# Retimed slot schedule of the fused phase: wider offsets for steps, tail and routing, with the query and output projections split into smaller slot pieces

A Trainium2 kernel in raw Bass, reviewed for correctness before it was run.

## The reference

~~~python
import jax, jax.numpy as jnp
from jax import lax
import numpy as np
D_MODEL = 1024
BATCH = 1
SEQ = 1024
DEPTH = 1
DEC_BATCH = 1
DEC_SEQ = 32
PAST_LEN = 2048
CHUNK = 64
HEAD_DIM = 64
N_SB_HEADS = 8
N_SWA_HEADS = 8
N_SWA_KV_HEADS = 2
SWA_GROUP = N_SWA_HEADS // N_SWA_KV_HEADS
WINDOW = 128
N_BAND = WINDOW // CHUNK + 1
SB_BLOCK = 128
SB_WIDTH = N_SB_HEADS * HEAD_DIM
SWA_WIDTH = N_SWA_HEADS * HEAD_DIM
SWA_KV_WIDTH = N_SWA_KV_HEADS * HEAD_DIM
MIX_WIDTH = SB_WIDTH + SWA_WIDTH
IN_WIDTH = 3 * SB_WIDTH + SWA_WIDTH + 2 * SWA_KV_WIDTH
SPLITS = (SB_WIDTH, 2 * SB_WIDTH, 3 * SB_WIDTH, 3 * SB_WIDTH + SWA_WIDTH,
          3 * SB_WIDTH + SWA_WIDTH + SWA_KV_WIDTH)
N_KEYS = 128
N_EXPERTS = N_KEYS * N_KEYS
N_PEER_HEADS = 8
PEER_QUERY_DIM = 256
PEER_HALF = PEER_QUERY_DIM // 2
PEER_TOPK = 16
PEER_BLOCK = 128
RMS_EPS = 1e-6
kernel_name = 'stickbreak_swa_peer_streaming_step'
def rms_norm(x, g):
    xf = x.astype(jnp.float32)
    y = xf * lax.rsqrt(jnp.mean(xf * xf, axis=-1, keepdims=True) + RMS_EPS)
    return (y * g.astype(jnp.float32)).astype(x.dtype)
def alibi_slopes():
    h = np.arange(1, N_SWA_HEADS + 1, dtype=np.float32)
    slopes = (2.0 ** (-8.0 * h / N_SWA_HEADS)).astype(np.float32)
    return jnp.asarray(slopes).reshape(N_SWA_KV_HEADS, SWA_GROUP)
def project_heads(xn, w_in):
    b, t, _ = xn.shape
    p = xn @ w_in
    q_sb, k_sb, v_sb, q_sw, k_sw, v_sw = jnp.split(p, SPLITS, axis=-1)
    q_sb = q_sb.reshape(b, t, N_SB_HEADS, HEAD_DIM)
    k_sb = k_sb.reshape(b, t, N_SB_HEADS, HEAD_DIM)
    v_sb = v_sb.reshape(b, t, N_SB_HEADS, HEAD_DIM)
    q_sw = q_sw.reshape(b, t, N_SWA_KV_HEADS, SWA_GROUP, HEAD_DIM)
    k_sw = k_sw.reshape(b, t, N_SWA_KV_HEADS, HEAD_DIM)
    v_sw = v_sw.reshape(b, t, N_SWA_KV_HEADS, HEAD_DIM)
    return q_sb, k_sb, v_sb, q_sw, k_sw, v_sw
def stick_breaking(q, k, v, q_pos, k_pos):
    z = jnp.einsum('bqhd,bshd->bhqs', q, k).astype(jnp.float32) * (HEAD_DIM ** -0.5)
    visible = (k_pos[None, :] < q_pos[:, None])[None, None]
    log_keep = jnp.where(visible, jax.nn.log_sigmoid(-z), 0.0)
    between = lax.cumsum(log_keep, axis=3, reverse=True) - log_keep
    a = jnp.where(visible, jnp.exp(jax.nn.log_sigmoid(z) + between), 0.0)
    return jnp.einsum('bhqs,bshd->bqhd', a.astype(v.dtype), v)
def sb_prompt(q, k, v):
    s = q.shape[1]
    outs = []
    for i in range(s // SB_BLOCK):
        lo, hi = i * SB_BLOCK, (i + 1) * SB_BLOCK
        outs.append(stick_breaking(q[:, lo:hi], k[:, :hi], v[:, :hi],
                                   jnp.arange(lo, hi), jnp.arange(hi)))
    return jnp.concatenate(outs, axis=1)
def sink_window_attention(q, k, v, q_pos, k_pos, slopes, sinks):
    s = jnp.einsum('bnqkgd,bnskd->bnkgqs', q, k).astype(jnp.float32) * (HEAD_DIM ** -0.5)
    dist = jnp.abs(q_pos[:, :, None] - k_pos[:, None, :]).astype(jnp.float32)
    s = s - slopes[None, None, :, :, None, None] * dist[None, :, None, None, :, :]
    s = jnp.where((k_pos >= 0)[None, :, None, None, None, :], s, -jnp.inf)
    sink = sinks.astype(jnp.float32).reshape(N_SWA_KV_HEADS, SWA_GROUP)[None, None, :, :, None, None]
    m = jnp.maximum(jnp.max(s, axis=-1, keepdims=True), sink)
    p = jnp.exp(s - m)
    w = p / (jnp.sum(p, axis=-1, keepdims=True) + jnp.exp(sink - m))
    return jnp.einsum('bnkgqs,bnskd->bnqkgd', w.astype(v.dtype), v)
def swa_prompt(q, k, v, slopes, sinks):
    b, s = q.shape[:2]
    nc = s // CHUNK
    qc = q.reshape(b, nc, CHUNK, N_SWA_KV_HEADS, SWA_GROUP, HEAD_DIM)
    pad = ((0, 0), (WINDOW, 0), (0, 0), (0, 0))
    kc = jnp.pad(k, pad).reshape(b, nc + N_BAND - 1, CHUNK, N_SWA_KV_HEADS, HEAD_DIM)
    vc = jnp.pad(v, pad).reshape(b, nc + N_BAND - 1, CHUNK, N_SWA_KV_HEADS, HEAD_DIM)
    kb = jnp.concatenate([kc[:, j:j + nc] for j in range(N_BAND)], axis=2)
    vb = jnp.concatenate([vc[:, j:j + nc] for j in range(N_BAND)], axis=2)
    q_pos = jnp.arange(s).reshape(nc, CHUNK)
    k_pos = (jnp.arange(nc) * CHUNK)[:, None] - WINDOW + jnp.arange(N_BAND * CHUNK)[None, :]
    o = sink_window_attention(qc, kb, vb, q_pos, k_pos, slopes, sinks)
    return o.reshape(b, s, SWA_WIDTH)
def swa_sample(q, kb, vb, past, slopes, sinks):
    b, t = q.shape[:2]
    q_pos = past + jnp.arange(t)
    k_pos = past - WINDOW + jnp.arange(WINDOW + t)
    o = sink_window_attention(q[:, None], kb[:, None], vb[:, None], q_pos[None], k_pos[None], slopes, sinks)
    return o.reshape(b, t, SWA_WIDTH)
def peer_ffn(x, w_q, keys_1, keys_2, u, v):
    lead = x.shape[:-1]
    xt = x.reshape(-1, D_MODEL)
    t = xt.shape[0]
    q = (xt @ w_q).reshape(t, N_PEER_HEADS, 2, PEER_HALF)
    s1 = jnp.einsum('thd,nd->thn', q[:, :, 0], keys_1).astype(jnp.float32)
    s2 = jnp.einsum('thd,nd->thn', q[:, :, 1], keys_2).astype(jnp.float32)
    v1, i1 = lax.top_k(s1, PEER_TOPK)
    v2, i2 = lax.top_k(s2, PEER_TOPK)
    cand = (v1[..., :, None] + v2[..., None, :]).reshape(t, N_PEER_HEADS, PEER_TOPK * PEER_TOPK)
    cidx = (i1[..., :, None] * N_KEYS + i2[..., None, :]).reshape(t, N_PEER_HEADS, PEER_TOPK * PEER_TOPK)
    best, pos = lax.top_k(cand, PEER_TOPK)
    idx = jnp.take_along_axis(cidx, pos, axis=-1)
    gate = jax.nn.softmax(best, axis=-1).astype(x.dtype)
    npad = (-t) % PEER_BLOCK
    xb = jnp.pad(xt, ((0, npad), (0, 0))).reshape(-1, PEER_BLOCK, D_MODEL)
    ib = jnp.pad(idx, ((0, npad), (0, 0), (0, 0))).reshape(-1, PEER_BLOCK, N_PEER_HEADS, PEER_TOPK)
    gb = jnp.pad(gate, ((0, npad), (0, 0), (0, 0))).reshape(-1, PEER_BLOCK, N_PEER_HEADS, PEER_TOPK)
    def expert_block(args):
        xs, ids, gs = args
        hid = jax.nn.gelu(jnp.einsum('thkd,td->thk', u[ids], xs), approximate=False)
        return jnp.einsum('thk,thkd->td', gs * hid, v[ids])
    y = lax.map(expert_block, (xb, ib, gb)).reshape(-1, D_MODEL)[:t]
    return y.reshape(*lead, D_MODEL)
def block_tail(x, o_sb, o_sw, g_sb, g_sw, w_out, g_ffn, w_q, keys_1, keys_2, u, v):
    b, t = x.shape[:2]
    merged = jnp.concatenate([rms_norm(o_sb.reshape(b, t, SB_WIDTH), g_sb),
                              rms_norm(o_sw.reshape(b, t, SWA_WIDTH), g_sw)], axis=-1)
    h = x + merged @ w_out
    return h + peer_ffn(rms_norm(h, g_ffn), w_q, keys_1, keys_2, u, v)
def setup_inputs(seed: int = 0) -> dict:
    key = jax.random.key(seed)
    ks = jax.random.split(key, 20)
    def nrm(k, shape, scale):
        return jax.random.normal(k, shape, jnp.float32) * scale
    return {
        'x_prompt': nrm(ks[0], (BATCH, SEQ, D_MODEL), 1.0),
        'x_sample': nrm(ks[1], (DEC_BATCH, DEC_SEQ, D_MODEL), 1.0),
        'cache_sb_k': nrm(ks[2], (DEPTH, DEC_BATCH, PAST_LEN, N_SB_HEADS, HEAD_DIM), 1.0),
        'cache_sb_v': nrm(ks[3], (DEPTH, DEC_BATCH, PAST_LEN, N_SB_HEADS, HEAD_DIM), 1.0),
        'cache_swa_k': nrm(ks[4], (DEPTH, DEC_BATCH, WINDOW, N_SWA_KV_HEADS, HEAD_DIM), 1.0),
        'cache_swa_v': nrm(ks[5], (DEPTH, DEC_BATCH, WINDOW, N_SWA_KV_HEADS, HEAD_DIM), 1.0),
        'norm_mix': 1.0 + nrm(ks[6], (DEPTH, D_MODEL), 0.1),
        'w_in': nrm(ks[7], (DEPTH, D_MODEL, IN_WIDTH), D_MODEL ** -0.5),
        'swa_sinks': nrm(ks[8], (DEPTH, N_SWA_HEADS), 1.0),
        'norm_sb_out': 1.0 + nrm(ks[9], (DEPTH, SB_WIDTH), 0.1),
        'norm_swa_out': 1.0 + nrm(ks[10], (DEPTH, SWA_WIDTH), 0.1),
        'w_out': nrm(ks[11], (DEPTH, MIX_WIDTH, D_MODEL), MIX_WIDTH ** -0.5),
        'norm_ffn': 1.0 + nrm(ks[12], (DEPTH, D_MODEL), 0.1),
        'w_peer_q': nrm(ks[13], (DEPTH, D_MODEL, N_PEER_HEADS * PEER_QUERY_DIM), D_MODEL ** -0.5),
        'peer_keys_1': nrm(ks[14], (DEPTH, N_KEYS, PEER_HALF), PEER_HALF ** -0.5),
        'peer_keys_2': nrm(ks[15], (DEPTH, N_KEYS, PEER_HALF), PEER_HALF ** -0.5),
        'peer_u': nrm(ks[16], (DEPTH, N_EXPERTS, D_MODEL), D_MODEL ** -0.5),
        'peer_v': nrm(ks[17], (DEPTH, N_EXPERTS, D_MODEL), 0.5),
        'norm_final': 1.0 + nrm(ks[18], (D_MODEL,), 0.1),
    }
def reference(x_prompt, x_sample, cache_sb_k, cache_sb_v, cache_swa_k, cache_swa_v,
              norm_mix, w_in, swa_sinks, norm_sb_out, norm_swa_out, w_out, norm_ffn,
              w_peer_q, peer_keys_1, peer_keys_2, peer_u, peer_v, norm_final):
    slopes = alibi_slopes()
    past = cache_sb_k.shape[2]
    xp, xs = x_prompt, x_sample
    p_sb_k, p_sb_v, p_sw_k, p_sw_v = [], [], [], []
    s_sb_k, s_sb_v, s_sw_k, s_sw_v = [], [], [], []
    for l in range(DEPTH):
        q_sb, k_sb, v_sb, q_sw, k_sw, v_sw = project_heads(rms_norm(xp, norm_mix[l]), w_in[l])
        o_sb = sb_prompt(q_sb, k_sb, v_sb)
        o_sw = swa_prompt(q_sw, k_sw, v_sw, slopes, swa_sinks[l])
        xp = block_tail(xp, o_sb, o_sw, norm_sb_out[l], norm_swa_out[l], w_out[l], norm_ffn[l],
                        w_peer_q[l], peer_keys_1[l], peer_keys_2[l], peer_u[l], peer_v[l])
        p_sb_k.append(k_sb)
        p_sb_v.append(v_sb)
        p_sw_k.append(k_sw[:, -WINDOW:])
        p_sw_v.append(v_sw[:, -WINDOW:])
        t = xs.shape[1]
        q_sb, k_sb, v_sb, q_sw, k_sw, v_sw = project_heads(rms_norm(xs, norm_mix[l]), w_in[l])
        k_all = jnp.concatenate([cache_sb_k[l], k_sb], axis=1)
        v_all = jnp.concatenate([cache_sb_v[l], v_sb], axis=1)
        o_sb = stick_breaking(q_sb, k_all, v_all, past + jnp.arange(t), jnp.arange(past + t))
        kw = jnp.concatenate([cache_swa_k[l], k_sw], axis=1)
        vw = jnp.concatenate([cache_swa_v[l], v_sw], axis=1)
        o_sw = swa_sample(q_sw, kw, vw, past, slopes, swa_sinks[l])
        xs = block_tail(xs, o_sb, o_sw, norm_sb_out[l], norm_swa_out[l], w_out[l], norm_ffn[l],
                        w_peer_q[l], peer_keys_1[l], peer_keys_2[l], peer_u[l], peer_v[l])
        s_sb_k.append(k_sb)
        s_sb_v.append(v_sb)
        s_sw_k.append(kw[:, -WINDOW:])
        s_sw_v.append(vw[:, -WINDOW:])
    y_prompt = rms_norm(xp, norm_final)
    y_sample = rms_norm(xs, norm_final)
    return (y_prompt, y_sample,
            jnp.stack(p_sb_k), jnp.stack(p_sb_v), jnp.stack(p_sw_k), jnp.stack(p_sw_v),
            jnp.stack(s_sb_k), jnp.stack(s_sb_v), jnp.stack(s_sw_k), jnp.stack(s_sw_v))
_drawn_inputs = setup_inputs
def setup_inputs(seed=0):
    import zlib
    import numpy as np
    out = dict(_drawn_inputs(seed))
    spreads = {}
    factors = {}
    for name, (base, spread) in spreads.items():
        noise = np.random.default_rng([zlib.crc32(name.encode()), seed]).standard_normal(out[name].shape)
        drawn = base * np.exp(spread * noise) if base else spread * noise
        out[name] = __import__('jax').numpy.asarray(drawn.astype(out[name].dtype))
    for name, factor in factors.items():
        out[name] = (out[name] * factor).astype(out[name].dtype)
    return out
~~~

## The kernel before

This version passed the check below.

Parts that the change does not touch are left out, as marked.

~~~python
from contextlib import ExitStack
import numpy as np
import concourse.bass as bass
from concourse import mybir
ALU = mybir.AluOpType
ACT = mybir.ActivationFunctionType
AXX = mybir.AxisListType.X
F32 = mybir.dt.float32
U32 = mybir.dt.uint32
P = 128
DM = 1024
DK = DM // P
SEQ = 1024
NT = SEQ // P
TS = 32
TOK = SEQ + TS
PAST = 2048
HD = 64
NH = 8
SBW = NH * HD
WIN = 128
CHUNK = 64
KVW = 2 * HD
INW = 3 * SBW + SBW + 2 * KVW
C_QSB, C_KV, C_QSW, C_KVSW, C_END = 0, 4, 12, 16, 18
NATW = 2 * SBW + 2 * KVW
PH = 8
TOPK = 16
NKEY = 128
QH = 128
EPS = 1e-6
SCALE = HD ** -0.5
MASKED = -1e30
FAR = 1e32
LOWEST = -3.0e38
RING = 7
COPIES = P // TS
PART = TOPK // COPIES
def constants():
# ... lines 40 to 42 left out
    c = {
# ... lines 44 to 48 left out
        "iota": np.tile(np.concatenate([s[:TOPK] * TOPK, s[:TOPK]]).astype(np.float32), (P, 1)),
# ... lines 50 to 56 left out
    c["fold"] = np.tile(np.eye(TS, dtype=np.float32), (P // TS, 1))
# ... lines 58 to 73 left out
def projection_phase(nc, io, w_q, w_out, s_w_late):
    with ExitStack() as ctx:
        sb = lambda name, shape: ctx.enter_context(nc.sbuf_tensor(name, shape, F32))
        ps = lambda name, shape: ctx.enter_context(nc.psum_tensor(name, shape, F32))
        sem = lambda name: ctx.enter_context(nc.semaphore(name))
# ... lines 79 to 130 left out
        def _(sp):
            sp.dma_start(ident[:], io["ident"]).then_inc(s_const, 16)
            sp.dma_start(g_mix[:], io["norm_mix"].rearrange("o (k p) -> p (o k)", p=P),
                         allow_slow_non_contiguous=True).then_inc(s_const, 16)
            for t in range(NT + 1):
                if t >= 4:
# ... lines 137 to 139 left out
            def load_w(c, s):
                src = io["w_in"].rearrange("(k p) n -> p k n", p=P)[:, :, bass.ds(c * P, P)]
                sp.dma_start(w[:, s, :, :], src).then_inc(s_w[s], 16)
            load_w(0, 0)
            load_w(1, 1)
# ... lines 145 to 151 left out
        def _(act):
# ... lines 153 to 162 left out
            def evacuate(c, s, pair, kv, lo):
                act.wait_ge(s_mm, c + 1)
                act.wait_ge(s_st[s], pair * 16)
                act.wait_ge(s_tr, {C_QSB: 2, C_QSW: 10, C_KVSW: 10}[lo] if kv is None or lo == C_KVSW else kv + 1)
                scale = SCALE if kv is None else 1.0
                nc.scalar.activation(stage[:, s, 0:512], acc[s][:, 0:512], ACT.Copy, scale=scale)
# ... lines 169 to 172 left out
        def _(dve):
# ... lines 174 to 193 left out
            def evacuate(c, s, pair, kv, lo):
                dve.wait_ge(s_mm, c + 1)
                dve.wait_ge(s_st[s], pair * 16)
                dve.wait_ge(s_tr, {C_QSB: 2, C_QSW: 10, C_KVSW: 10}[lo] if kv is None or lo == C_KVSW else kv + 1)
                nc.vector.tensor_scalar(stage[:, s, 512:1024], acc[s][:, 512:1024],
                                        SCALE if kv is None else 1.0, None, ALU.mult).then_inc(s_evD, 1)
            def natural(c, s, pair, kv, lo):
                if kv is None:
# ... lines 202 to 208 left out
        def _(pe):
# ... lines 210 to 219 left out
            pe.wait_ge(s_xnT, 2 + NT + 1)
            def project(c, s, pair, kv, lo):
                pe.wait_ge(s_w[s], (pair + 1) * 16)
                pe.wait_ge(s_evA, c + 1)
                pe.wait_ge(s_evD, c + 1)
# ... lines 225 to 234 left out
            def turn_natural(c, s, pair, kv, lo):
# ... lines 236 to 240 left out
                for t in range(NT):
                    nc.tensor.transpose(turn[:, t * P:(t + 1) * P], stage[:, s, t * P:(t + 1) * P], ident[:])
                nc.tensor.transpose(acc[s][0:TS, 1152:1280], stage[:, s, SEQ:TOK], ident[:]).then_inc(s_tr, 1)
            columns(pe, [project, turn_natural])
        @block.gpsimd
        def _(pool):
            def store(c, s, pair, kv, lo):
                pool.wait_ge(s_evA, c + 3)
                pool.wait_ge(s_evD, c + 3)
                pool.dma_start(io["projT"][c, :, :], stage[:, s, :]).then_inc(s_st[s], 16)
            def store_natural(c, s, pair, kv, lo):
                if kv is None:
                    return
                pool.wait_ge(s_nat, kv + 1)
                col = bass.ds(kv * P, P)
                pool.dma_start(io["nat"][0:SEQ, col].rearrange("(t p) n -> p t n", p=P),
                               nat[:, s, 0:NT, :]).then_inc(s_ns[s], 16)
                pool.dma_start(io["nat"][SEQ:TOK, col], nat[0:TS, s, NT, :]).then_inc(s_ns[s], 16)
            columns(pool, [store, store_natural])
            for s in range(2):
                pool.wait_ge(s_st[s], C_END // 2 * 16)
                pool.wait_ge(s_ns[s], NATW // P // 2 * 32)
def blocks_of(t):
    return t + 1 if t < NT else 1 + PAST // P
def steps_of(t):
    return 2 * blocks_of(t) if t < NT else blocks_of(t)
STEP0 = [sum(steps_of(a) for a in range(t)) for t in range(NT + 2)]
def route_slot(t, head):
    return 4 * head - 22 if t == 0 else t * P - 54 + 9 * head
def tail_slot(t):
    return route_slot(t, 0) - 23
def window_slot(t, w):
    return tail_slot(t) - 20 + 4 * w
def step_slot(t, e):
    return window_slot(t, 0) - 2 - 4 * (steps_of(t) - e)
FIRST_SLOT = step_slot(0, 0) - 8
GATHERS = (NT + 1) * P - 3 * TS
LAST_SLOT = GATHERS + 24
STEP_AT = {step_slot(t, e): (t, e) for t in range(NT + 1) for e in range(steps_of(t))}
WINDOW_AT = {window_slot(t, w): (t, w) for t in range(NT + 1) for w in range(4)}
TAIL_AT = {tail_slot(t): t for t in range(NT + 1)}
ROUTE_AT = {route_slot(t, head): (t, head) for t in range(NT + 1) for head in range(PH)}
GROUP_AT = {(g + 1) * TS: g for g in range(GATHERS // TS)}
X_AT = {TS * (g - 1) + 2 * b if g else 2 * b - 18: (g, b) for g in range(GATHERS // TS) for b in range(2)}
FINISH_AT = {min((t + 1) * P, GATHERS): t for t in range(NT + 1)}
def fused_phase(nc, io, w_q, w_out, s_w):
    with ExitStack() as ctx:
        def sb(name, shape, dt=F32):
            return ctx.enter_context(nc.sbuf_tensor("f_" + name, shape, dt))
        ps = lambda name, shape: ctx.enter_context(nc.psum_tensor("f_" + name, shape, F32))
        sem = lambda name: ctx.enter_context(nc.semaphore("f_" + name))
# ... lines 292 to 298 left out
        sinks = sb("sinks", [P, NH])
        g_out = sb("g_out", [P, DK])
        g_ffn = sb("g_ffn", [P, DK])
        g_final = sb("g_final", [P, DM])
        keysT = sb("keysT", [P, 2, NKEY])
# ... lines 304 to 356 left out
        S = {n: sem(n) for n in names}
        S_UV = [sem(f"uv{i}") for i in range(RING)]
        S_Q = [sem(f"q_pad{i}") for i in range(2)]
        S_K = [sem(f"kT{i}") for i in range(2)]
        S_V = [sem(f"v{i}") for i in range(2)]
# ... lines 362 to 386 left out
        def _(sync):
# ... lines 388 to 392 left out
            for dst, g in ((g_out[:, 0:4], "norm_sb_out"), (g_out[:, 4:8], "norm_swa_out"), (g_ffn[:], "norm_ffn")):
                sync.dma_start(dst, io[g].rearrange("o (k p) -> p (o k)", p=P),
                               allow_slow_non_contiguous=True).then_inc(S["const"], 16)
            sync.dma_start(g_final[:], io["norm_final"].partition_broadcast(P)).then_inc(S["const"], 16)
            for f in range(2):
# ... lines 398 to 500 left out
            for n in range(FIRST_SLOT, LAST_SLOT):
                if (at := STEP_AT.get(n + 6)) and at[1] == 0:
                    load_step_q(at[0])
                if (at := STEP_AT.get(n + 6)) and at[0] < NT:
                    load_k(*at)
                if (at := STEP_AT.get(n + 3)) and at[0] == NT:
                    load_k(*at)
                if (at := STEP_AT.get(n)) and at[0] < NT:
                    load_v(*at)
                if (at := STEP_AT.get(n - 4)) and at[0] == NT:
                    load_v(*at)
                if (at := STEP_AT.get(n - 1)):
                    t, e = at
                    if t < NT and e == t:
                        load_window_q(t, 0, e + 1)
                    if e == steps_of(t) - 1:
                        for f in range(2 if t == NT else 1):
                            load_window_q(t, 1 - f, e + 1)
                        load_kw(t)
                if (at := STEP_AT.get(n - 5)) and at[1] == steps_of(at[0]) - 1:
                    load_window(at[0])
                if (t := TAIL_AT.get(n - 7)) is not None:
                    load_x(t)
                if (t := TAIL_AT.get(n - 15)) is not None:
                    store_h(t)
                if TAIL_AT.get(n - 19) == 0:
                    load_h(0)
                if (t := FINISH_AT.get(n - 16)) is not None:
                    store_y(t)
                    if t < NT:
                        load_h(t + 1)
                if 8 <= n < 8 + 2 * len(copies) and n % 2 == 0:
                    dst, src = copies[n // 2 - 4]
                    sync.dma_start(dst, src).then_inc(S["copies"], 16)
            sync.wait_ge(S["copies"], 160)
            sync.wait_ge(S["y_stored"], (NT + 1) * 16)
        @block.gpsimd
        def _(pool):
            nc.gpsimd.memset(q_pad[:], 0.0).then_inc(S["zeroed"], 1)
            hold(pool, S["const"], 14 * 16)
            def routed_by(tick):
                g, t, j, head, _ = expert_of(4 * tick)
                return t * PH + head + 1
            def spread_gates(tick):
                g, t, j, head, _ = expert_of(4 * tick)
                if tick >= 4:
                    pool.wait_ge(S["diag"], (tick - 3) * 2)
                full = [P, PART, TS]
                nc.gpsimd.tensor_tensor(gate_fold[:, tick % 4, :, :], fold[:].unsqueeze(1).broadcast_to(full),
                                        gates[:, t % 2, head, j * PART:(j + 1) * PART].unsqueeze(2).broadcast_to(full),
                                        ALU.mult).then_inc(S["gate_fold"], 1)
            hold(pool, S["routed"], 1)
            spread_gates(0)
            for n in range(GATHERS):
                g, t, j, head, rank = expert_of(n)
                if rank == 0:
                    hold(pool, S["routed"], t * PH + head + 1)
                if rank == 3 and n + 1 < GATHERS:
                    hold(pool, S["routed"], routed_by(n // 4 + 1))
# ... lines 560 to 567 left out
        def _(act):
# ... lines 569 to 612 left out
            def window_turned(t, w):
# ... lines 614 to 622 left out
                last.then_inc(S["pTe"], 1)
            def merged_squares(t):
                rows = rows_of(t)
                act.wait_ge(S["msw"], t + 1)
                nc.scalar.activation(work[0:rows, 2 * 512:3 * 512], o_sb[0:rows, :], ACT.Square, accum_out=stat[0:rows, 0, 0:1])
                nc.scalar.activation(work[0:rows, 3 * 512:4 * 512], merged[0:rows, 512:1024], ACT.Square,
                                     accum_out=stat[0:rows, 0, 1:2]).then_inc(S["ssq"], 1)
            def merged_guess(t):
                rows = rows_of(t)
                act.wait_ge(S["mean2"], t + 1)
                log_table()
                rsqrt_guess(nc, act, stat[0:rows, 1, :], stat[0:rows, 2, :], stat[0:rows, 3, :]).then_inc(S["guess2"], 1)
            def merged_scale(t):
                rows = rows_of(t)
                act.wait_ge(S["mB"], t + 1)
                nc.scalar.activation(merged[0:rows, 0:512], o_sb[0:rows, :], ACT.Copy,
                                     scale=stat[0:rows, 5, 0:1]).then_inc(S["mA"], 1)
            def h_square(t):
                rows = rows_of(t)
                act.wait_ge(S["h"], t + 1)
                nc.scalar.activation(xn[0:rows, :], merged[0:rows, :], ACT.Square,
                                     accum_out=stat[0:rows, 0, 0:1]).then_inc(S["ssh"], 1)
            def h_guess(t):
                rows = rows_of(t)
                act.wait_ge(S["meanh"], t + 1)
                log_table()
                rsqrt_guess(nc, act, stat[0:rows, 1, 0:1], stat[0:rows, 2, 0:1],
                            stat[0:rows, 3, 0:1]).then_inc(S["guessh"], 1)
            def xn_turned(t):
                act.wait_ge(S["tx"], t + 1)
                if t:
                    act.wait_ge(S["q"], t * PH)
                    act.wait_ge(S["x_mm"], 8 * t)
                for k in range(DK):
# ... lines 657 to 660 left out
                    last = nc.scalar.activation(out, turned, ACT.Copy, scale=g_ffn[:, k:k + 1])
                last.then_inc(S["xTe"], 1)
            def copy_x(g, b):
                act.wait_ge(S["x_mm"], 2 * g + b + 1)
                if g >= 2:
                    act.wait_ge(S["dot"], (g - 1) * TS)
                nc.scalar.activation(x_rep[:, g % 2, b * 512:(b + 1) * 512], o_sw[:], ACT.Copy).then_inc(S["x_rep"], 1)
            def copy_q(r):
                act.wait_ge(S["q"], r + 1)
                if r:
                    act.wait_ge(S["qt"], r)
                nc.scalar.activation(q[:], q_ps[:, 0:2 * QH], ACT.Copy).then_inc(S["qe"], 1)
            def copy_qT(r):
                act.wait_ge(S["qt"], r + 1)
                if r:
                    act.wait_ge(S["scores"], r)
                nc.scalar.activation(qT[:].rearrange("p f t -> p (f t)"), q_ps[:, 0:2 * P], ACT.Copy).then_inc(S["qTe"], 1)
            def exp_gate(r):
                act.wait_ge(S["best"], r + 1)
                nc.scalar.activation(gate[:], best[:], ACT.Exp, bias=total[:, 0:1],
# ... lines 681 to 701 left out
            def square(t):
                rows = rows_of(t)
                act.wait_ge(S["added"], 2 * min(4 * t + 4, GATHERS // TS))
                nc.scalar.activation(y_part[0:rows, :], y[0:rows, :], ACT.Square,
                                     accum_out=y_stat[0:rows, 0:1]).then_inc(S["squares"], 1)
            def guess(t):
                rows = rows_of(t)
                act.wait_ge(S["mean"], t + 1)
                log_table()
                rsqrt_guess(nc, act, y_stat[0:rows, 1:2], y_stat[0:rows, 2:3], y_stat[0:rows, 3:4]).then_inc(S["guess"], 1)
            for n in range(FIRST_SLOT, LAST_SLOT):
                if (g := GROUP_AT.get(n - 2)) is not None:
                    group_out(g)
                if (at := X_AT.get(n - 1)):
                    copy_x(*at)
                if (at := STEP_AT.get(n - 5)):
                    weights(*at)
                if (at := STEP_AT.get(n - 1)):
                    softplus(*at)
                if (at := WINDOW_AT.get(n - 3)):
                    window_exp(*at)
                if (at := WINDOW_AT.get(n - 5)):
                    window_turned(*at)
                for offset, stage in ((1, merged_squares), (3, merged_guess), (5, merged_scale), (15, h_square),
                                      (17, h_guess), (21, xn_turned)):
                    if (t := TAIL_AT.get(n - offset)) is not None:
                        stage(t)
                for offset, stage in ((1, copy_q), (2, copy_qT), (8, exp_gate)):
                    if (at := ROUTE_AT.get(n - offset)):
                        stage(at[0] * PH + at[1])
                for offset, stage in ((11, square), (13, guess)):
                    if (t := FINISH_AT.get(n - offset)) is not None:
                        stage(t)
                if n % 2 == 1 and 0 <= n < GATHERS:
                    experts(n // 2)
        @block.vector
        def _(dve):
            dve.wait_ge(S["const"], 14 * 16)
            def dot(n):
                g = n // TS
# ... lines 742 to 810 left out
            def merged_mean(t):
                rows = rows_of(t)
                dve.wait_ge(S["ssq"], t + 1)
                nc.vector.tensor_scalar(stat[0:rows, 1, :], stat[0:rows, 0, :], 1.0 / 512, EPS,
                                        ALU.mult, ALU.add).then_inc(S["mean2"], 1)
            def merged_scale(t):
                rows = rows_of(t)
                dve.wait_ge(S["guess2"], t + 1)
# ... lines 819 to 822 left out
            def merged_turned(t):
                rows = rows_of(t)
                dve.wait_ge(S["tm"], t + 1)
                nc.vector.tensor_tensor(mergedT[:, :, 0:rows], z[:].rearrange("p (k t) -> p k t", k=DK)[:, :, 0:rows],
                                        g_out[:].unsqueeze(2).broadcast_to([P, DK, rows]), ALU.mult).then_inc(S["mTe"], 1)
            def residual(t):
                rows = rows_of(t)
                dve.wait_ge(S["op"], t + 1)
                dve.wait_ge(S["x_in"], t * 16 + 16)
                nc.vector.tensor_tensor(merged[0:rows, :], z[0:rows, :], merged[0:rows, :], ALU.add).then_inc(S["h"], 1)
            def h_mean(t):
                rows = rows_of(t)
                dve.wait_ge(S["ssh"], t + 1)
                nc.vector.tensor_scalar(stat[0:rows, 1, 0:1], stat[0:rows, 0, 0:1], 1.0 / DM, EPS,
                                        ALU.mult, ALU.add).then_inc(S["meanh"], 1)
            def h_scale(t):
                rows = rows_of(t)
                dve.wait_ge(S["guessh"], t + 1)
# ... lines 841 to 843 left out
                nc.vector.tensor_scalar(xn[0:rows, :], merged[0:rows, :], stat[0:rows, 5, 0:1], None,
                                        ALU.mult).then_inc(S["xn"], 1)
            def first_eight(r):
                dve.wait_ge(S["scores"], r + 1)
                for f in range(2):
                    nc.vector.max(val[:, f, 0:8], q_ps[:, f * NKEY:(f + 1) * NKEY])
                dve.drain()
                for f in range(2):
                    scores = q_ps[:, f * NKEY:(f + 1) * NKEY]
                    nc.vector.max_index(ind[:, f, 0:8], val[:, f, 0:8], scores)
                    last = nc.vector.match_replace(cut[:, f, :], val[:, f, 0:8], scores, LOWEST)
                last.then_inc(S["cut"], 1)
            def second_eight(r):
                dve.drain()
                for f in range(2):
                    nc.vector.max(val[:, f, 8:16], cut[:, f, :])
                dve.drain()
                for f in range(2):
                    nc.vector.max_index(ind[:, f, 8:16], val[:, f, 8:16], cut[:, f, :])
            def candidates(r):
                dve.drain()
                nc.vector.tensor_copy(indf[:], ind[:])
# ... lines 866 to 873 left out
                nc.vector.match_replace(cand_cut.rearrange("p a b -> p (a b)"), best[:, 0:8], flat, LOWEST)
            def choose(r):
                dve.drain()
                flat = cand_cut.rearrange("p a b -> p (a b)")
# ... lines 878 to 880 left out
                nc.vector.max_index(pos[:, 8:16], best[:, 8:16], flat).then_inc(S["best"], 1)
            def look_up(r):
                dve.drain()
                nc.vector.tensor_scalar(place[:, 0, :], pos[:], 16 * 15, None, ALU.bitwise_and)
# ... lines 885 to 892 left out
                nc.vector.tensor_tensor(pick[:], pick[:], indf[:].unsqueeze(2).broadcast_to(full), ALU.mult)
            def pack(r):
                dve.drain()
                nc.vector.tensor_reduce(chosen[:], pick[:], AXX, ALU.add)
# ... lines 897 to 903 left out
                nc.vector.tensor_scalar(packed[:, :, 1], gate[:], total[:, 2:3], None, ALU.mult).then_inc(S["packed"], 1)
            def spread(r):
                t, head = divmod(r, PH)
                n = TOPK if t < NT else PART
                dve.wait_ge(S["sel"], r + 1)
                if t >= 2:
                    dve.wait_ge(S["gate_fold"], (t - 1) * TS - PH + head + 1)
                of = sel_ps[:, 0:2 * n].rearrange("p (k two) -> p k two", two=2)
                nc.vector.tensor_copy(idx[:, t % 2, head, 0:n], of[:, :, 0])
                nc.vector.tensor_copy(gates[:, t % 2, head, 0:n], of[:, :, 1]).then_inc(S["routed"], 1)
            def add(g, b):
                rows = slice(g % 4 * TS, (g % 4 + 1) * TS)
# ... lines 916 to 929 left out
                nc.vector.scalar_tensor_tensor(y_part[0:rows, :], y[0:rows, :], y_stat[0:rows, 5:6], g_final[0:rows, :],
                                               ALU.mult, ALU.mult).then_inc(S["y_out"], 1)
            for n in range(FIRST_SLOT, LAST_SLOT):
                if 0 <= n < GATHERS:
                    dot(n)
                if (at := STEP_AT.get(n - 3)):
                    keep(*at)
                if (at := WINDOW_AT.get(n - 1)):
                    window_max(*at)
                if (at := WINDOW_AT.get(n - 4)):
                    window_sum(*at)
                for offset, stage in ((0, merge_window), (2, merged_mean), (4, merged_scale), (8, merged_turned),
                                      (14, residual), (16, h_mean), (18, h_scale)):
                    if (t := TAIL_AT.get(n - offset)) is not None:
                        stage(t)
                for offset, stage in ((11, spread), (9, pack), (8, look_up), (7, choose), (6, candidates),
                                      (5, second_eight), (4, first_eight)):
                    if (at := ROUTE_AT.get(n - offset)):
                        stage(at[0] * PH + at[1])
                for b in range(2):
                    if (g := GROUP_AT.get(n - 5 - 4 * b)) is not None:
                        add(g, b)
                for offset, stage in ((12, mean), (14, scale_y)):
                    if (t := FINISH_AT.get(n - offset)) is not None:
                        stage(t)
        @block.tensor
        def _(pe):
            pe.wait_ge(S["const"], 14 * 16)
            for f in range(2):
                last = nc.tensor.transpose(q_ps[:, f * NKEY:(f + 1) * NKEY], y[:, f * QH:(f + 1) * QH], ident[:])
            last.then_inc(S["keys_turn"], 1)
            pe.wait_ge(S["keys_copied"], 1)
            def scores(t, e):
                s, f, b = step(t, e)
                if e < 2 and t:
                    pe.wait_ge(S["xTe"], t)
                elif e >= 2:
                    pe.wait_ge(S["a"], s - 1)
                n = rows_of(t)
                keys = keys_of(t, b)
                if t < NT:
                    pe.wait_ge(S_Q[f], 64 * t + 32)
                    pe.wait_ge(S_K[e % 2], half_loads(t, e) * 16)
                    for m in range(2):
                        at = (e % 2) * 512 + m * 256
                        last = nc.tensor.matmul(z[:, at:at + 256], kT[:, (e % 2) * 256 + m * P:(e % 2) * 256 + (m + 1) * P],
                                                q_pad[:, f, m, :, :].rearrange("p a q -> p (a q)"),
                                                start=(m == 0), stop=False, skip_group_check=True)
                else:
                    for f in range(2):
# ... lines 980 to 986 left out
                last.then_inc(S["z"], 1)
            def sums(t, e):
                s, f, b = step(t, e)
                keys, width, n = keys_of(t, b), 512 if t < NT else 256, rows_of(t)
# ... lines 991 to 1032 left out
            def window_turn(t, w):
# ... lines 1034 to 1037 left out
                for i in range(2):
                    for b, size in window_blocks(t):
                        at = 512 + (2 * i + b) * P
                        last = nc.tensor.transpose(z[0:size, at:at + rows], win_s[0:rows, i, b * P:b * P + size],
                                                   ident[0:rows, 0:rows])
                last.then_inc(S["tp"], 1)
            def window_values(t, w):
                rows, f = rows_of(t), w // 2
                pe.wait_ge(S["pTe"], 4 * t + w + 1)
                if w == 0:
                    pe.wait_ge(S["dv"], dv_loads(t) * 16)
                    if t:
                        pe.wait_ge(S["msw"], t)
                        pe.wait_ge(S["x_rep"], sum(slot < window_slot(t, 0) + 6 for slot in X_AT))
                for i in range(2):
                    hd = 2 * w + i
                    for b, size in window_blocks(t):
                        last = nc.tensor.matmul(o_sw[0:rows, hd * HD:(hd + 1) * HD], win_pT[0:size, 2 * i + b, 0:rows],
                                                vw[0:size, b, f * HD:(f + 1) * HD],
                                                start=(hd == 0 and b == window_blocks(t)[0][0]), stop=False,
                                                skip_group_check=True)
                last.then_inc(S["pvw"], 1)
            def merged_turn(t):
                rows = rows_of(t)
                pe.wait_ge(S["mA"], t + 1)
                pe.wait_ge(S["mB"], t + 1)
                for k in range(DK):
                    last = nc.tensor.transpose(z[:, k * P:k * P + rows], merged[0:rows, k * P:(k + 1) * P],
                                               ident[0:rows, 0:rows])
                last.then_inc(S["tm"], 1)
            def project(t, quarter):
                rows = rows_of(t)
                if quarter == 0:
                    pe.wait_ge(S["mTe"], t + 1)
                    pe.wait_ge(s_w[1], 16)
                for k in (2 * quarter, 2 * quarter + 1):
                    for b in range(2):
                        last = nc.tensor.matmul(z[0:rows, b * 512:(b + 1) * 512], mergedT[:, k, 0:rows],
                                                w_out[:, k, b * 512:(b + 1) * 512], start=(k == 0),
                                                stop=(k == DK - 1), skip_group_check=True)
                if quarter == 3:
                    last.then_inc(S["op"], 1)
            def xn_turn(t):
                rows = rows_of(t)
                pe.wait_ge(S["xn"], t + 1)
                for k in range(DK):
                    last = nc.tensor.transpose(z[:, k * P:k * P + rows], xn[0:rows, k * P:(k + 1) * P],
                                               ident[0:rows, 0:rows])
                last.then_inc(S["tx"], 1)
            def copies_of_x(g, b, n):
                t = g // 4
                pe.wait_ge(S["xTe"], t + 1)
                pe.wait_ge(S["msw"], sum(slot < n for slot in TAIL_AT))
                if g or b:
                    pe.wait_ge(S["x_rep"], 2 * g + b)
                for k in range(4 * b, 4 * b + 4):
                    for c in range(COPIES):
                        last = nc.tensor.matmul(o_sw[c * TS:(c + 1) * TS, k % 4 * P:(k % 4 + 1) * P],
                                                xnT[:, k, g % 4 * TS:(g % 4 + 1) * TS], ident[:], start=True, stop=True,
                                                skip_group_check=True)
                last.then_inc(S["x_mm"], 1)
            def queries(r):
                t, head = divmod(r, PH)
                if head == 0:
                    pe.wait_ge(S["xTe"], t + 1)
                if r == 0:
                    pe.wait_ge(s_w[0], 16)
                if r:
                    pe.wait_ge(S["cut"], r)
                for k in range(DK):
                    last = nc.tensor.matmul(q_ps[:, 0:2 * QH], xnT[:, k, :], w_q[:, k, head * 2 * QH:(head + 1) * 2 * QH],
                                            start=(k == 0), stop=(k == DK - 1))
                last.then_inc(S["q"], 1)
            def turn_queries(r):
                pe.wait_ge(S["qe"], r + 1)
                for f in range(2):
                    last = nc.tensor.transpose(q_ps[:, f * P:(f + 1) * P], q[:, f * QH:(f + 1) * QH], ident[:])
                last.then_inc(S["qt"], 1)
            def key_scores(r):
                pe.wait_ge(S["qTe"], r + 1)
                for f in range(2):
                    last = nc.tensor.matmul(q_ps[:, f * NKEY:(f + 1) * NKEY], qT[:, f, :], keysT[:, f, :],
                                            start=True, stop=True)
                last.then_inc(S["scores"], 1)
            def sel_free(n, routed):
                added = sum(slot + 4 + 4 * b < n for slot in GROUP_AT for b in range(2))
                if routed:
                    pe.wait_ge(S["routed"], routed)
                if added:
                    pe.wait_ge(S["added"], added)
            def select(r, n):
                t = r // PH
                pe.wait_ge(S["packed"], r + 1)
                sel_free(n, r)
                for j in range(4 if t < NT else 1):
                    for c in range(COPIES):
                        last = nc.tensor.matmul(sel_ps[c * TS:(c + 1) * TS, j * 8:(j + 1) * 8], ident[:, j * TS:(j + 1) * TS],
                                                packed[:, c * PART:(c + 1) * PART, :].rearrange("p k two -> p (k two)"),
                                                start=True, stop=True, skip_group_check=True)
                last.then_inc(S["sel"], 1)
            def fold_group(g, b, n):
                pe.wait_ge(S["y_ev"], g + 1)
                sel_free(n, sum(slot + 10 <= n for slot in ROUTE_AT))
                rows = slice(g % 4 * TS, (g % 4 + 1) * TS)
                nc.tensor.matmul(sel_ps[rows, :], fold[:], y_part[:, b * 512:(b + 1) * 512], start=True, stop=True,
                                 skip_group_check=True).then_inc(S["y_fold"], 1)
            def experts(batch):
                tick, first = batch // 2, batch % 2 * 2
                opens = tick % PH == 0
                pe.wait_ge(S["diag"], batch + 1)
                if opens and tick:
                    pe.wait_ge(S["y_ev"], tick // PH)
                for b in range(2):
                    for i in range(first, first + 2):
                        n = tick * PART + i
                        last = nc.tensor.matmul(y_acc[i * TS:(i + 1) * TS, b * 512:(b + 1) * 512], diag[:, tick % 2, i, :],
                                                uv[:, n % RING, DM + b * 512:DM + (b + 1) * 512],
                                                start=opens, stop=False, skip_group_check=True)
                        if b == 1:
                            last.then_inc(S["vmm"], 1)
            for n in range(FIRST_SLOT, LAST_SLOT):
                if n % 2 == 1 and 0 <= n - 3 < GATHERS:
                    experts(n // 2 - 1)
                if (at := STEP_AT.get(n)):
                    scores(*at)
                if (at := STEP_AT.get(n - 4)):
                    sums(*at)
                if (at := STEP_AT.get(n - 7)):
                    values(*at)
                if (at := WINDOW_AT.get(n)):
                    window_scores(*at)
                if (at := WINDOW_AT.get(n - 4)):
                    window_turn(*at)
                if (at := WINDOW_AT.get(n - 6)):
                    window_values(*at)
                for offset, stage in ((6, merged_turn), (19, xn_turn)):
                    if (t := TAIL_AT.get(n - offset)) is not None:
                        stage(t)
                for quarter in range(4):
                    if (t := TAIL_AT.get(n - 9 - quarter)) is not None:
                        project(t, quarter)
                if (at := X_AT.get(n)):
                    copies_of_x(*at, n)
                for offset, stage in ((3, key_scores), (2, turn_queries), (0, queries)):
                    if (at := ROUTE_AT.get(n - offset)):
                        stage(at[0] * PH + at[1])
                if (at := ROUTE_AT.get(n - 10)):
                    select(at[0] * PH + at[1], n)
                for b in range(2):
                    if (g := GROUP_AT.get(n - 4 - 4 * b)) is not None:
                        fold_group(g, b, n)
OUTPUTS = {
    "y_prompt": (1, SEQ, DM), "y_sample": (1, TS, DM),
    "sb_k_prompt": (1, 1, SEQ, NH, HD), "sb_v_prompt": (1, 1, SEQ, NH, HD),
    "swa_k_prompt": (1, 1, WIN, 2, HD), "swa_v_prompt": (1, 1, WIN, 2, HD),
    "sb_k_sample": (1, 1, TS, NH, HD), "sb_v_sample": (1, 1, TS, NH, HD),
    "swa_k_sample": (1, 1, WIN, 2, HD), "swa_v_sample": (1, 1, WIN, 2, HD),
}
SCRATCH = {
# ... lines 1197 to 1200 left out
INPUT_SHAPES = {
    "x_prompt": (SEQ, DM), "x_sample": (TS, DM), "cache_sb_k": (PAST, SBW), "cache_sb_v": (PAST, SBW),
    "cache_swa_k": (WIN, KVW), "cache_swa_v": (WIN, KVW), "norm_mix": (1, DM), "w_in": (DM, INW),
    "swa_sinks": (1, NH), "norm_sb_out": (1, SBW), "norm_swa_out": (1, SBW), "w_out": (2 * SBW, DM),
    "norm_ffn": (1, DM), "w_peer_q": (DM, PH * 2 * QH), "peer_keys_1": (NKEY, QH), "peer_keys_2": (NKEY, QH),
    "norm_final": (1, DM),
}
# ... lines 1208 to 1218 left out
def kernel(**inputs):
# ... lines 1220 to 1223 left out
    io = {n: nc.dram_tensor(n, a.shape, F32, kind="ExternalInput").ap() for n, a in arrays.items()}
    for n, shape in OUTPUTS.items():
        io[n] = nc.dram_tensor(f"out_{n}", shape, F32, kind="ExternalOutput").ap()
    for n, shape in SCRATCH.items():
        io[n] = nc.dram_tensor(f"scratch_{n}", shape, F32, kind="Internal").ap()
    with ExitStack() as ctx:
        w_q = ctx.enter_context(nc.sbuf_tensor("w_q", [P, DK, PH * 2 * QH], F32))
        w_out = ctx.enter_context(nc.sbuf_tensor("w_out_sb", [P, DK, DM], F32))
        s_w = [ctx.enter_context(nc.semaphore(n)) for n in ("w_q_loaded", "w_out_loaded")]
# ... lines 1233 to 1237 left out
~~~

## The change

The fused phase interleaves attention steps, window attention, the block tail, expert routing and the gathered expert work by giving each stage a slot offset on each engine. This change spreads the stages so that an engine waits less often on a result that was only just issued. The output projection goes from four quarters to eight single-k pieces, and the query projection becomes two halves in neighbouring slots. Routing, tail, window and step start slots move earlier to make room for the longer chains, and the step loop issues `sums` before the next `scores`.

~~~diff
--- before.py
+++ after.py
@@ -265,18 +265,18 @@
 def steps_of(t):
     return 2 * blocks_of(t) if t < NT else blocks_of(t)
 STEP0 = [sum(steps_of(a) for a in range(t)) for t in range(NT + 2)]
 def route_slot(t, head):
-    return 4 * head - 22 if t == 0 else t * P - 54 + 9 * head
+    return 4 * head - 29 if t == 0 else t * P - 60 + 9 * head
 def tail_slot(t):
-    return route_slot(t, 0) - 23
+    return route_slot(t, 0) - 28
 def window_slot(t, w):
     return tail_slot(t) - 20 + 4 * w
 def step_slot(t, e):
-    return window_slot(t, 0) - 2 - 4 * (steps_of(t) - e)
+    return window_slot(t, 0) - 6 - (4 if t < NT else 4) * (steps_of(t) - e)
 FIRST_SLOT = step_slot(0, 0) - 8
 GATHERS = (NT + 1) * P - 3 * TS
-LAST_SLOT = GATHERS + 24
+LAST_SLOT = GATHERS + 28
 STEP_AT = {step_slot(t, e): (t, e) for t in range(NT + 1) for e in range(steps_of(t))}
 WINDOW_AT = {window_slot(t, w): (t, w) for t in range(NT + 1) for w in range(4)}
 TAIL_AT = {tail_slot(t): t for t in range(NT + 1)}
 ROUTE_AT = {route_slot(t, head): (t, head) for t in range(NT + 1) for head in range(PH)}
@@ -520,11 +520,11 @@
                 if (at := STEP_AT.get(n - 5)) and at[1] == steps_of(at[0]) - 1:
                     load_window(at[0])
                 if (t := TAIL_AT.get(n - 7)) is not None:
                     load_x(t)
-                if (t := TAIL_AT.get(n - 15)) is not None:
+                if (t := TAIL_AT.get(n - 19)) is not None:
                     store_h(t)
-                if TAIL_AT.get(n - 19) == 0:
+                if TAIL_AT.get(n - 23) == 0:
                     load_h(0)
                 if (t := FINISH_AT.get(n - 16)) is not None:
                     store_y(t)
                     if t < NT:
@@ -711,23 +711,23 @@
                 rsqrt_guess(nc, act, y_stat[0:rows, 1:2], y_stat[0:rows, 2:3], y_stat[0:rows, 3:4]).then_inc(S["guess"], 1)
             for n in range(FIRST_SLOT, LAST_SLOT):
                 if (g := GROUP_AT.get(n - 2)) is not None:
                     group_out(g)
-                if (at := X_AT.get(n - 1)):
+                if (at := X_AT.get(n - 2)):
                     copy_x(*at)
-                if (at := STEP_AT.get(n - 5)):
+                if (at := STEP_AT.get(n - 6)):
                     weights(*at)
                 if (at := STEP_AT.get(n - 1)):
                     softplus(*at)
                 if (at := WINDOW_AT.get(n - 3)):
                     window_exp(*at)
                 if (at := WINDOW_AT.get(n - 5)):
                     window_turned(*at)
-                for offset, stage in ((1, merged_squares), (3, merged_guess), (5, merged_scale), (15, h_square),
-                                      (17, h_guess), (21, xn_turned)):
+                for offset, stage in ((1, merged_squares), (3, merged_guess), (5, merged_scale), (19, h_square),
+                                      (21, h_guess), (26, xn_turned)):
                     if (t := TAIL_AT.get(n - offset)) is not None:
                         stage(t)
-                for offset, stage in ((1, copy_q), (2, copy_qT), (8, exp_gate)):
+                for offset, stage in ((3, copy_q), (6, copy_qT), (13, exp_gate)):
                     if (at := ROUTE_AT.get(n - offset)):
                         stage(at[0] * PH + at[1])
                 for offset, stage in ((11, square), (13, guess)):
                     if (t := FINISH_AT.get(n - offset)) is not None:
@@ -938,13 +938,13 @@
                     window_max(*at)
                 if (at := WINDOW_AT.get(n - 4)):
                     window_sum(*at)
                 for offset, stage in ((0, merge_window), (2, merged_mean), (4, merged_scale), (8, merged_turned),
-                                      (14, residual), (16, h_mean), (18, h_scale)):
+                                      (18, residual), (20, h_mean), (22, h_scale)):
                     if (t := TAIL_AT.get(n - offset)) is not None:
                         stage(t)
-                for offset, stage in ((11, spread), (9, pack), (8, look_up), (7, choose), (6, candidates),
-                                      (5, second_eight), (4, first_eight)):
+                for offset, stage in ((18, spread), (14, pack), (13, look_up), (12, choose), (11, candidates),
+                                      (10, second_eight), (9, first_eight)):
                     if (at := ROUTE_AT.get(n - offset)):
                         stage(at[0] * PH + at[1])
                 for b in range(2):
                     if (g := GROUP_AT.get(n - 5 - 4 * b)) is not None:
@@ -1064,19 +1064,18 @@
                 for k in range(DK):
                     last = nc.tensor.transpose(z[:, k * P:k * P + rows], merged[0:rows, k * P:(k + 1) * P],
                                                ident[0:rows, 0:rows])
                 last.then_inc(S["tm"], 1)
-            def project(t, quarter):
-                rows = rows_of(t)
-                if quarter == 0:
+            def project(t, k):
+                rows = rows_of(t)
+                if k == 0:
                     pe.wait_ge(S["mTe"], t + 1)
                     pe.wait_ge(s_w[1], 16)
-                for k in (2 * quarter, 2 * quarter + 1):
-                    for b in range(2):
-                        last = nc.tensor.matmul(z[0:rows, b * 512:(b + 1) * 512], mergedT[:, k, 0:rows],
-                                                w_out[:, k, b * 512:(b + 1) * 512], start=(k == 0),
-                                                stop=(k == DK - 1), skip_group_check=True)
-                if quarter == 3:
+                for b in range(2):
+                    last = nc.tensor.matmul(z[0:rows, b * 512:(b + 1) * 512], mergedT[:, k, 0:rows],
+                                            w_out[:, k, b * 512:(b + 1) * 512], start=(k == 0),
+                                            stop=(k == DK - 1), skip_group_check=True)
+                if k == DK - 1:
                     last.then_inc(S["op"], 1)
             def xn_turn(t):
                 rows = rows_of(t)
                 pe.wait_ge(S["xn"], t + 1)
@@ -1095,20 +1094,22 @@
                         last = nc.tensor.matmul(o_sw[c * TS:(c + 1) * TS, k % 4 * P:(k % 4 + 1) * P],
                                                 xnT[:, k, g % 4 * TS:(g % 4 + 1) * TS], ident[:], start=True, stop=True,
                                                 skip_group_check=True)
                 last.then_inc(S["x_mm"], 1)
-            def queries(r):
+            def queries(r, half):
                 t, head = divmod(r, PH)
-                if head == 0:
-                    pe.wait_ge(S["xTe"], t + 1)
-                if r == 0:
-                    pe.wait_ge(s_w[0], 16)
-                if r:
-                    pe.wait_ge(S["cut"], r)
-                for k in range(DK):
+                if half == 0:
+                    if head == 0:
+                        pe.wait_ge(S["xTe"], t + 1)
+                    if r == 0:
+                        pe.wait_ge(s_w[0], 16)
+                    if r:
+                        pe.wait_ge(S["cut"], r)
+                for k in range(4 * half, 4 * half + 4):
                     last = nc.tensor.matmul(q_ps[:, 0:2 * QH], xnT[:, k, :], w_q[:, k, head * 2 * QH:(head + 1) * 2 * QH],
                                             start=(k == 0), stop=(k == DK - 1))
-                last.then_inc(S["q"], 1)
+                if half == 1:
+                    last.then_inc(S["q"], 1)
             def turn_queries(r):
                 pe.wait_ge(S["qe"], r + 1)
                 for f in range(2):
                     last = nc.tensor.transpose(q_ps[:, f * P:(f + 1) * P], q[:, f * QH:(f + 1) * QH], ident[:])
@@ -1136,9 +1137,9 @@
                                                 start=True, stop=True, skip_group_check=True)
                 last.then_inc(S["sel"], 1)
             def fold_group(g, b, n):
                 pe.wait_ge(S["y_ev"], g + 1)
-                sel_free(n, sum(slot + 10 <= n for slot in ROUTE_AT))
+                sel_free(n, sum(slot + 16 <= n for slot in ROUTE_AT))
                 rows = slice(g % 4 * TS, (g % 4 + 1) * TS)
                 nc.tensor.matmul(sel_ps[rows, :], fold[:], y_part[:, b * 512:(b + 1) * 512], start=True, stop=True,
                                  skip_group_check=True).then_inc(S["y_fold"], 1)
             def experts(batch):
@@ -1157,32 +1158,35 @@
                             last.then_inc(S["vmm"], 1)
             for n in range(FIRST_SLOT, LAST_SLOT):
                 if n % 2 == 1 and 0 <= n - 3 < GATHERS:
                     experts(n // 2 - 1)
+                if (at := STEP_AT.get(n - 4)):
+                    sums(*at)
                 if (at := STEP_AT.get(n)):
                     scores(*at)
-                if (at := STEP_AT.get(n - 4)):
-                    sums(*at)
-                if (at := STEP_AT.get(n - 7)):
+                if (at := STEP_AT.get(n - 8)):
                     values(*at)
                 if (at := WINDOW_AT.get(n)):
                     window_scores(*at)
                 if (at := WINDOW_AT.get(n - 4)):
                     window_turn(*at)
                 if (at := WINDOW_AT.get(n - 6)):
                     window_values(*at)
-                for offset, stage in ((6, merged_turn), (19, xn_turn)):
+                for offset, stage in ((6, merged_turn), (24, xn_turn)):
                     if (t := TAIL_AT.get(n - offset)) is not None:
                         stage(t)
-                for quarter in range(4):
-                    if (t := TAIL_AT.get(n - 9 - quarter)) is not None:
-                        project(t, quarter)
+                for k in range(DK):
+                    if (t := TAIL_AT.get(n - 9 - k)) is not None:
+                        project(t, k)
                 if (at := X_AT.get(n)):
                     copies_of_x(*at, n)
-                for offset, stage in ((3, key_scores), (2, turn_queries), (0, queries)):
+                for offset, stage in ((7, key_scores), (4, turn_queries)):
                     if (at := ROUTE_AT.get(n - offset)):
                         stage(at[0] * PH + at[1])
-                if (at := ROUTE_AT.get(n - 10)):
+                for half in range(2):
+                    if (at := ROUTE_AT.get(n - half)):
+                        queries(at[0] * PH + at[1], half)
+                if (at := ROUTE_AT.get(n - 16)):
                     select(at[0] * PH + at[1], n)
                 for b in range(2):
                     if (g := GROUP_AT.get(n - 4 - 4 * b)) is not None:
                         fold_group(g, b, n)
~~~

## The check

The check is the build for the chip, then a run in the instruction-level simulator with its race detector on. The run must end, and the outputs must be finite and agree with the reference within bounds. The ways it can end:

A. it passes
B. a data race: two accesses to the same memory (SBUF, PSUM or DRAM) that nothing orders, a PSUM bank conflict among them
C. a semaphore race: a wait that different increments can meet, or an increment or clear that is not ordered with a wait and can change what the wait sees
D. deadlock or hang: instructions wait on each other for ever, whether the build finds the cycle, the simulator stops, or the run times out
E. NaN or inf turns up in an output or on the way
F. wrong values: finite, but they differ from the reference by more than the check allows
G. a read of memory that was never written or still holds another tile's data, or an access out of bounds
H. the build refuses the kernel: no space, an operand or instruction that the hardware rules do not allow, or a check of the builder such as low-precision accumulation
I. the chip stops the program with an error

## The review, before the run

**Routing chain through `q_ps` (highest risk).** One PSUM tile carries a head's queries, their transposes and the key scores. It is handed over strictly:
- `queries(r)` waits `pe.wait_ge(S["cut"], r)`.
- `cut` is raised by `first_eight` on VectorE, which waits `S["scores"] >= r + 1`.
- `scores` is raised by `key_scores(r)` on TensorE.

So `key_scores(r)` must stand before `queries(r + 1)` in TensorE's own stream.

For t ≥ 1 the head spacing is 9. `key_scores` at +7 precedes the next `queries` at +9, which is sound.

For t = 0 the spacing is still 4: `return 4 * head - 29 if t == 0`. Head 0 starts at slot -29 and head 1 at -25. The TensorE stream is then:
- -29 and -28: `queries(0, 0)` and `queries(0, 1)`. ScalarE's `copy_q(0)` follows at -26.
- -25: `turn_queries(0)` at offset 4. Then, in the same slot, `queries(1, 0)` waits for `cut >= 1`.
- -22: `key_scores(0)` at offset 7.

`cut` can reach 1 only after `first_eight(0)`, which needs `scores >= 1`. That increment comes from `key_scores(0)`, which is queued behind the blocked wait on the same in-order engine. The cycle is TensorE at -25, VectorE at -20, TensorE at -22.

Nothing shown raises `cut` or `scores` by another route. ScalarE can finish `copy_qT(0)`, but TensorE never reaches its consumer. GpSimd then stays at `hold(pool, S["routed"], 1)`.

In the old version `key_scores` stood at +3, below the spacing of 4, so the same wait could be met.

**`o_sw` shared by window values and x copies.** New slots for t ≥ 1:
- `tail_slot` = 128t-88 and `window_slot(t, 0)` = 128t-108.
- `window_values` runs at 128t-102, -98, -94 and -90, and `merge_window` at 128t-88.
- `X_AT` has entries at 128t-96 and 128t-94, which fall inside that span.

The `msw` wait in `copies_of_x` counts only tails with `slot < n`, so it does not hold these copies back. The `x_rep` count in `window_values` excludes them.

For t = 1, `copies_of_x(2, 0)` at slot 32 overwrites the whole accumulator. `window_values(1, 2)` at slot 34 may also write while ScalarE's `copy_x(2, 0)` reads. This is a race and a wrong result, but it lies long after slot -25. In the old layout the values ran from 128t-91 and merged at 128t-77, clear of these copies.

**`xnT` reuse.** `xn_turned(t)` now falls at 128t-62, the slot of the last x copy of the previous block. ScalarE issues `copy_x(4t-1, 0)` earlier in that slot, so the `x_mm >= 8 * t` wait can be met. Safe.

**`z` between tail and steps.** The tail ends at 128t-62. The tightest successors are t = 6 to 7 (706 before 718) and t = 7 to 8 (834 before 842). Safe.

**Steps.** `weights` at +6 precedes `scores` two steps later at +8, and `a >= s - 1` covers the reuse of a z half. Placing `sums` first adds no backward dependency in the visible waits.

**Tail.** `project` covers k = 0..7 at +9..+16 and raises `op` once. `residual` is at +18, `h_scale` at +22, `xn_turn` at +24 and `xn_turned` at +26, all in order.

**Counts.** `q` still rises once per head, at half 1. Start and stop stay at k = 0 and k = 7. `fold_group` counts `slot + 16`, matching `select` at +16.

**Build, numerics, shapes.** No operand shape, dtype or allocation changes.

The place that deserves the least trust is `queries(1, 0)` at slot -25, on `pe.wait_ge(S["cut"], r)`.

A 0.01, B 0.04, C 0.01, D 0.91, E 0.005, F 0.015, G 0.005, H 0.004, I 0.001.

Forecast: D.

## The result

The version deadlocked.

~~~text
DeadlockException: Deadlock detected!
simulate(): machine quiescent with 42 timeline(s) still parked — deadlock:
  core 0 I-1276: parked on SemWait { wait: SyncWait { sync_type: semaphore, id: 128, ant_name: Some("f_z"), wait_mode: sem_ge_imm, wait_value: Some(3), wait_reg: None }, receive_overhead_ns: 0 }
  core 0 I-15330: parked on SemWait { wait: SyncWait { sync_type: semaphore, id: 166, ant_name: Some("f_scores"), wait_mode: sem_ge_imm, wait_value: Some(1), wait_reg: None }, receive_overhead_ns: 7 }
  core 0 I-15331: parked on DeviceAcquire { device: Engine { engine: DVE, component: WAIT_STAGE }, role: OTHER, parts: DeviceParts { mask: 65535, mode: 0 } }
  core 0 I-15332: parked on DeviceAcquire { device: Engine { engine: DVE, component: WAIT_STAGE }, role: OTHER, parts: DeviceParts { mask: 65535, mode: 0 } }
  core 0 I-2143: parked on SemWait { wait: SyncWait { sync_type: semaphore, id: 172, ant_name: Some("f_routed"), wait_mode: sem_ge_imm, wait_value: Some(1), wait_reg: None }, receive_overhead_ns: 8 }
  core 0 I-22536: parked on DeviceAcquire { device: Engine { engine: PE, component: WAIT_STAGE }, role: OTHER, parts: DeviceParts { mask: 65535, mode: 0 } }
  core 0 I-22536: parked on SemWait { wait: SyncWait { sync_type: semaphore, id: 167, ant_name: Some("f_cut"), wait_mode: sem_ge_imm, wait_value: Some(1), wait_reg: None }, receive_overhead_ns: 29 }
  core 0 I-22537: parked on DeviceAcquire { device: Engine { engine: PE, component: WAIT_STAGE }, role: OTHER, parts: DeviceParts { mask: 65535, mode: 0 } }
  core 0 I-22538: parked on DeviceAcquire { device: Engine { engine: PE, component: WAIT_STAGE }, role: OTHER, parts: DeviceParts { mask: 65535, mode: 0 } }
  core 0 I-22539: parked on DeviceAcquire { device: Engine { engine: PE, component: WAIT_STAGE }, role: OTHER, parts: DeviceParts { mask: 65535, mode: 0 } }
  core 0 I-22540: parked on DeviceAcquire { device: Engine { engine: PE, component: WAIT_STAGE }, role: OTHER, parts: DeviceParts { mask: 65535, mode: 0 } }
  core 0 I-22541: parked on DeviceAcquire { device: Engine { engine: PE, component: WAIT_STAGE }, role: OTHER, parts: DeviceParts { mask: 65535, mode: 0 } }
  core 0 I-22542: parked on DeviceAcquire { device: Engine { engine: PE, component: WAIT_STAGE }, role: OTHER, parts: DeviceParts { mask: 65535, mode: 0 } }
  core 0 I-22543: parked on DeviceAcquire { device: Engine { engine: PE, component: WAIT_STAGE }, role: OTHER, parts: DeviceParts { mask: 65535, mode: 0 } }
[cut]
~~~

## Why

**The lines.** In tile 0 the heads are still 4 slots apart: `return 4 * head - 29 if t == 0`. The change stretches one head's TensorE chain from `queries` to `key_scores` to 7 slots: `for offset, stage in ((7, key_scores), (4, turn_queries)):`. Before, `key_scores` stood at offset 3, inside the spacing.

**TensorE in code order.** Head 0 starts at slot -29 and head 1 at -25.
- Slots -29 and -28: the two halves of `queries` for r = 0.
- Slot -25: `turn_queries(0)`, then `queries(1, 0)`, which waits `pe.wait_ge(S["cut"], r)` with r = 1.
- Slot -22: `key_scores(0)`, which raises `scores` to 1.

**VectorE.** At slot -20 `first_eight(0)` waits `dve.wait_ge(S["scores"], r + 1)`, and only afterwards raises `cut`.

The waiter on `cut` therefore stands before the producer of `scores` in one in-order stream. TensorE waits for VectorE's `cut`, VectorE waits for TensorE's `scores`, and `key_scores(0)` is never issued.

**The message.**
- The PE-parked I-22536 waits on `f_cut` with value 1, which fits `queries(1, 0)`. The PE entries after it are queued behind its wait stage.
- I-15330 waits on `f_scores` with value 1, which fits `first_eight(0)`, with DVE entries queued behind.
- `f_routed` with value 1 fits `hold(pool, S["routed"], 1)`, a consequence.
- `f_z` with value 3 is also a consequence. `scores` raises `z` once per step. Tile 0's two steps run at slots -91 and -87, and the third would run at -2, past the block. The text does not name that waiter's engine.

The list is cut, so ScalarE's place is not shown. By the code it should stop at slot -22, in `copy_q(1)`, for want of `q` at 2.

**Smallest repair (not run).** No repair is shown. With the new offsets kept, the tile 0 spacing must be at least 7. At exactly 7, `key_scores` of head r and `queries` of head r + 1 share a slot, and the code issues `key_scores` first. The start must move earlier too. `spread` is at +18, so keeping -29 would put head 7's at slot 38. Its gathers appear to be due from about slot 28 (`expert_of` is left out), and `dot` stands in the same VectorE stream.

`return 7 * head - 50 if t == 0` leaves head 7's `spread` at slot 17, where it is now. The tail, window and step slots of tile 0 follow by derivation. This cures the cycle, since producer then precedes waiter. It silences nothing.

**What has no part in it.** Tiles 1 and up use a spacing of 9, above 7. The eight-piece `project`, the order of `sums` and `scores`, the tail offsets, `store_h`, `load_h` and the `slot + 16` count play no part. Splitting `queries` is not needed for the cycle, because the wait on `cut` stands at the head's own slot, before its first matmul, either way. Moving all of routing earlier with the same spacing does not help.

**A second suspect, not reached.** For t ≥ 1 `window_values` now falls at 128t-102 to 128t-90, with `merge_window` at 128t-88. `copies_of_x` writes the same `o_sw` at 128t-96 and 128t-94. Its `msw` count, `sum(slot < n for slot in TAIL_AT)`, does not include that tail. Before, the values began at 128t-91 and merged at 128t-77, clear of these copies. By the visible waits the accumulator would be overwritten. The run stopped earlier, so this is not shown, and the spacing repair does not touch it. The evidence does not settle whether the kernel would pass after that repair alone.

## On a chip

It would hang on a chip as well. The Trainium skill page "TensorE: Matmul & The Clock Gate" says only weight loads are pulled ahead while matmuls stay in program order, and the page "Debugging Trainium Hangs" lists unsatisfiable semaphore waits as a cause of hangs. No chip run is shown.

## The review in hindsight

The review was right in both letter and cause. The deciding step was to check the handover of `q_ps` as a rule on one stream: "`key_scores(r)` must stand before `queries(r + 1)` in TensorE's own stream". It then put numbers in for tile 0 separately from the tiles with spacing 9.

The order inside slot -25 was also read from the code, with `turn_queries(0)` first and then the blocked `queries(1, 0)`. The parked waits on `f_cut` and `f_scores`, both with value 1, are the two it named, and it foresaw GpSimd at `routed` as well.

It did not follow ScalarE on to its next stop, `copy_q(1)` at slot -22, but the forecast did not depend on that. Its finding about `o_sw` remains untested, because the run ended long before those slots.

## What to carry to other kernels

When stage offsets in a slot schedule are stretched, compare every trip spacing with the offset of the last stage that must precede the next trip's first wait on the same engine. Do this for each branch of the slot formula, since a special first tile may keep its old spacing. Where producer and waiter of a buffer handover share one in-order engine, check their order within a slot too.
